# A change to a kernel

A Trainium2 kernel in Tile. Each change is traced through the code before it is run; then its result is given, and at the end why.

## The inputs

From the reference program:

~~~python
D_MODEL = 2048
BATCH = 1
SEQ = 512
DEPTH = 2
EXPAND = 2
D_INNER = EXPAND * D_MODEL
CONV_K = 4
EPS = 1e-6
LRU_WIDTH = D_INNER // 2
LRU_BLOCKS = 16
LRU_BLOCK = LRU_WIDTH // LRU_BLOCKS
LRU_C = 8.0
MLSTM_WIDTH = D_INNER - LRU_WIDTH
MLSTM_HEADS = 4
MLSTM_DV = MLSTM_WIDTH // MLSTM_HEADS
MLSTM_DQK = MLSTM_DV // 2
MLSTM_CHUNK = 64
MLSTM_GATE_IN = MLSTM_HEADS * (2 * MLSTM_DQK + MLSTM_DV)
EVEN_IN = LRU_WIDTH + MLSTM_WIDTH + D_INNER
SSD_HEADDIM = 64
SSD_HEADS = D_INNER // SSD_HEADDIM
SSD_GROUPS = 8
SSD_HPG = SSD_HEADS // SSD_GROUPS
SSD_STATE = 128
SSD_CHUNK = 128
SSD_CONV_DIM = D_INNER + 2 * SSD_GROUPS * SSD_STATE
SSD_IN = D_INNER + SSD_CONV_DIM + SSD_HEADS
N_EVEN = (DEPTH + 1) // 2
N_ODD = DEPTH // 2
kernel_name = "hybrid_rglru_mlstm_ssd_trunk"
~~~

The reference program's inputs, by name, type and shape:

~~~text
x: float32 [1, 512, 2048]
e_norm: float32 [1, 2048]
e_w_in: float32 [1, 2048, 8192]
e_conv_l_w: float32 [1, 4, 2048]
e_conv_l_b: float32 [1, 2048]
e_lru_wa: float32 [1, 16, 128, 128]
e_lru_ba: float32 [1, 2048]
e_lru_wx: float32 [1, 16, 128, 128]
e_lru_bx: float32 [1, 2048]
e_lru_lam: float32 [1, 2048]
e_conv_m_w: float32 [1, 4, 2048]
e_conv_m_b: float32 [1, 2048]
e_w_q: float32 [1, 4, 512, 256]
e_w_k: float32 [1, 4, 512, 256]
e_w_v: float32 [1, 4, 512, 512]
e_w_o: float32 [1, 4, 512, 512]
e_w_if: float32 [1, 4096, 8]
e_b_if: float32 [1, 8]
e_m_norm: float32 [1, 4, 512]
e_w_out: float32 [1, 4096, 2048]
o_norm: float32 [1, 2048]
o_w_in: float32 [1, 2048, 10304]
o_conv_w: float32 [1, 4, 6144]
o_conv_b: float32 [1, 6144]
o_dt_bias: float32 [1, 64]
o_a_log: float32 [1, 64]
o_d_skip: float32 [1, 64]
o_gnorm: float32 [1, 4096]
o_w_out: float32 [1, 4096, 2048]
final_norm: float32 [2048]
~~~

## The kernel

This version passes the check below.

~~~python
from contextlib import ExitStack
import numpy as np
import concourse.bass as bass
import concourse.tile as tile
from concourse import mybir
from concourse._compat import with_exitstack
F32 = mybir.dt.float32
F32R = mybir.dt.float32r
AF = mybir.ActivationFunctionType
ALU = mybir.AluOpType
PSUM = bass.MemoryType.PSUM
DRAM = bass.MemoryType.DRAM
P = 128
S = 512
D = 2048
KD = D // P
EPS = 1e-6
NH = 4
NG = 8
_W = [
    ("e_norm", 16),
    ("ident", 128), ("mask", 128), ("gsel", 36), ("o_norm", 16), ("f_norm", 16),
    ("cl_w", 64), ("cl_b", 16), ("ba", 16), ("bx", 16), ("lam", 16),
    ("cm_w", 64), ("cm_b", 16), ("m_norm", 16), ("b_i", 1), ("b_f", 1),
    ("oc_w", 192), ("oc_b", 48), ("dskip", 32), ("gnorm", 32),
    ("dt_b", 1), ("a_log", 1),
]
OFF = {}
_o = 0
for _n, _c in _W:
    OFF[_n] = (_o, _c)
    _o += _c
NPAR = _o
LAG = dict(P=6, rs=2, late=3, dtr=15, CB=5, xtr=4, st=3, yo=1, att_rs=3, vtr=2, aitr=12, num=4, pr=3)
QS = [(5, 10)] * (NG - 1) + [(3, 6)]
@with_exitstack
def trunk(ctx, tc, x_t, par, w_in0, w_qkvo, w_lru, w_if, w_out0, w_in1, w_out1, out):
    nc = tc.nc
    v, sc, gp, pe = nc.vector, nc.scalar, nc.gpsimd, nc.tensor
    MUL, ADD, SUB, MAX, MIN = ALU.mult, ALU.add, ALU.subtract, ALU.max, ALU.min
    cst = ctx.enter_context(tc.tile_pool(name="cst", bufs=1))
    wp = ctx.enter_context(tc.tile_pool(name="wp", bufs=3))
    pmm = ctx.enter_context(tc.tile_pool(name="pmm", bufs=3, space=PSUM))
    pax = ctx.enter_context(tc.tile_pool(name="pax", bufs=4, space=PSUM))
    pon = ctx.enter_context(tc.tile_pool(name="pon", bufs=1, space=PSUM))
    dr = ctx.enter_context(tc.tile_pool(name="dr", bufs=1, space=DRAM))
    def dma(o, i):
        return nc.sync.dma_start(o, i)
    prm = cst.tile([P, NPAR], F32, name="prm")
    def pc(name, j=0, n=1):
        o = OFF[name][0] + j
        return prm[:, o:o + n]
    ident = pc("ident", 0, 128)
    mask = pc("mask", 0, 128)
    eps = cst.tile([P, 1], F32, name="eps")
    v.memset(eps, EPS)
    ones_r = cst.tile([P, P], F32R, name="ones_r")
    ones = ones_r.bitcast(F32)
    r_bc = cst.tile([P, S], F32, name="r_bc")
    acc_t = cst.tile([P, KD, S], F32, name="acc")
    acc = [acc_t[:, k] for k in range(KD)]
    xh = [cst.tile([P, S], F32R, name=f"xh{k}") for k in range(KD)]
    xl = [cst.tile([P, S], F32R, name=f"xl{k}") for k in range(KD)]
    xpairs = list(zip(xh, xl))
    raws = [cst.tile([P, S + 3], F32, name=f"raw{i}") for i in range(2)]
    for t in raws:
        v.memset(t[:, 0:3], 0.0)
    raw_i = [0]
    def next_raw():
        raw_i[0] += 1
        return raws[raw_i[0] % len(raws)]
    gens = []
    def spawn(g):
        gens.append([0, g])
        step(gens[-1])
    def step(e):
        try:
            e[0] = next(e[1])
        except StopIteration:
            gens.remove(e)
    def tick():
        for e in list(gens):
            e[0] -= 1
            if e[0] <= 0:
                step(e)
    def drain():
        while gens:
            tick()
    def load_w(src, n=512, dst=None):
        with tc.high_priority(offset=3000):
            raw = wp.tile([P, 512], F32, tag="wraw", name="wraw")
            if dst is None:
                hi = wp.tile([P, 512], F32R, tag="whi", name="whi", bufs=4)
                lo = wp.tile([P, 512], F32R, tag="wlo", name="wlo", bufs=4)
            else:
                hi, lo = dst
            nc.sync.dma_start(raw[:, :n], src)
            sc.copy(hi[:, :n], raw[:, :n])
            v.tensor_tensor(lo[:, :n], raw[:, :n], hi[:, :n].bitcast(F32), op=SUB)
        return hi, lo
    def mm3(ps, w, mov, first, last):
        (wh, wl), (mh, ml) = w, mov
        pe.matmul(ps, wh, mh, start=first, stop=False)
        pe.matmul(ps, wh, ml, start=False, stop=False)
        pe.matmul(ps, wl, mh, start=False, stop=last)
    def proj(ps, chunks, mov):
        n = len(mov)
        i = 0
        for c, src in enumerate(chunks):
            hi, lo = load_w(src)
            for kk in range(4):
                ks = slice(kk * P, (kk + 1) * P)
                mm3(ps, (hi[:, ks], lo[:, ks]), mov[i], i == 0, i == n - 1)
                i += 1
            if c < len(chunks) - 1:
                tick()
    def split(hi, lo, src):
        sc.copy(hi, src)
        v.tensor_tensor(lo, src, hi.bitcast(F32), op=SUB)
    def mmt(name="mm"):
        return pmm.tile([P, S], F32, tag="mm", name=name)
    def axt(name="ax"):
        return pax.tile([P, S], F32, tag="ax", name=name)
    def recip(dst, src, w=S):
        for o in range(0, w, P):
            v.reciprocal(dst[:, o:o + P], src[:, o:o + P])
    def rstd(dst, ssq, n):
        hi, lo = st("rh", F32R), st("rl", F32R)
        split(hi, lo, ssq)
        yield LAG["rs"]
        ps = axt("rs")
        pe.matmul(ps, ones_r, hi, start=True, stop=False)
        pe.matmul(ps, ones_r, lo, start=False, stop=True)
        tmp = st("std")
        sc.activation(tmp, ps, AF.Sqrt, bias=eps, scale=1.0 / n)
        recip(dst, tmp)
    def log1p(dst, e, t1, t2):
        v.tensor_scalar(t1, e, 2.0, None, op0=ADD)
        v.reciprocal(t1, t1)
        v.tensor_tensor(t1, e, t1, op=MUL)
        v.tensor_tensor(t2, t1, t1, op=MUL)
        v.tensor_scalar(dst, t2, 1.0 / 15, 1.0 / 13, op0=MUL, op1=ADD)
        for c in (11, 9, 7, 5, 3, 1):
            v.tensor_tensor(dst, dst, t2, op=MUL)
            v.tensor_scalar(dst, dst, 1.0 / c, None, op0=ADD)
        v.scalar_tensor_tensor(dst, t1, 2.0, dst, op0=MUL, op1=MUL)
    def softplus(dst, x, s, t0, t1, t2):
        v.scalar_tensor_tensor(t0, x, -1.0, x, op0=MUL, op1=MAX)
        sc.activation(t0, t0, AF.Exp, scale=-1.0)
        log1p(dst, t0, t1, t2)
        v.tensor_scalar(t0, x, s, 0.0, op0=MUL, op1=MAX)
        v.tensor_tensor(dst, dst, t0, op=ADD)
    def evac(o, a, b, op):
        with tc.high_priority(offset=1000):
            v.tensor_tensor(o, a, b, op=op)
    def conv(dst, raw, w, b):
        sc.activation(dst, raw[:, 3:3 + S], AF.Identity, bias=b, scale=w[:, 3:4])
        for i in range(3):
            v.scalar_tensor_tensor(dst, raw[:, i:i + S], w[:, i:i + 1], dst, op0=MUL, op1=ADD)
    def prenorm(k, norm):
        sc.mul(xh[k], acc[k], pc(norm, k))
        v.scalar_tensor_tensor(xl[k], acc[k], pc(norm, k), xh[k].bitcast(F32), op0=MUL, op1=SUB)
    def sumsq(src, first, ssq, sq, eng=gp):
        if first:
            sc.activation(ssq, src, AF.Square)
        else:
            sc.activation(sq, src, AF.Square)
            eng.tensor_tensor(ssq, ssq, sq, op=ADD)
    def outproj(w_out, g, ys, js, done=None):
        for j in js:
            ps = mmt("po")
            proj(ps, [w_out[j, g]], ys)
            evac(acc[j], acc[j], ps, ADD)
            if done is not None:
                done(j)
            tick()
    def cols(w, j):
        return [w[j, c] for c in range(4)]
    qd = [dr.tile([2, P, S], F32, name=f"qd{h}") for h in range(NH)]
    kd = [dr.tile([2, P, S], F32, name=f"kd{h}") for h in range(NH)]
    vd = [dr.tile([P, 4, S], F32, name=f"vd{h}") for h in range(NH)]
    od = [dr.tile([4, P, S], F32, name=f"od{h}") for h in range(NH)]
    md = dr.tile([2 * NH, S], F32, name="md")
    pL0 = tc.tile_pool(name="L0", bufs=1)
    L0 = pL0.__enter__()
    sp = [L0, 7]
    def st(name="s", dt=F32):
        return sp[0].tile([P, S], dt, tag="s", name=name, bufs=sp[1])
    nlam = L0.tile([P, 16], F32, name="nlam")
    aiT = L0.tile([P, 16], F32, name="aiT")
    ln = [L0.tile([P, 16], F32, name=f"ln{i}") for i in range(3)]
    n0 = OFF["ident"][0]
    dma(prm[:, :n0], par[:, :n0])
    dma(acc_t[:, 0:1], x_t[:, 0:1])
    dma(acc_t[:, 1:2], x_t[:, 1:2])
    for k in range(2, KD, 2):
        dma(acc_t[:, k:k + 2], x_t[:, k:k + 2])
        if k == 4:
            dma(prm[:, n0:], par[:, n0:])
    for k in range(KD):
        prenorm(k, "e_norm")
    v.tensor_scalar(ones_r, mask, 0.0, 1.0, op0=MUL, op1=ADD)
    ssq0 = [st("ssq0"), st("ssq0b")]
    for k in range(KD):
        sumsq(acc[k], k < 2, ssq0[k % 2], None if k < 2 else st("sq"), gp if k % 2 else v)
    def yslot(name):
        return (L0.tile([P, S], F32R, tag="yh", name=name + "h", bufs=8),
                L0.tile([P, S], F32R, tag="yl", name=name + "l", bufs=8))
    pA = tc.tile_pool(name="A", bufs=1)
    PA = pA.__enter__()
    wif = PA.tile([P, 32, 8], F32, name="wif")
    dma(wif, w_if)
    ps_g = pon.tile([P, S], F32, tag="on", name="ps_g")
    v.memset(ps_g, 0.0)
    gcount = [0]
    def gate_mm(kt, rhs):
        for i in range(4):
            pe.matmul(ps_g[32 * i:32 * i + 8, :], wif[:, kt[i]], rhs[i],
                      start=(gcount[0] == 0), stop=(gcount[0] == 7), tile_position=(0, 32 * i))
        gcount[0] += 1
    for h in range(NH):
        xm, xc = [], []
        for t in range(4):
            j = 4 * h + t
            ps = mmt("xm")
            proj(ps, cols(w_in0, 16 + j), xpairs)
            if j == 0:
                v.tensor_tensor(ssq0[0], ssq0[0], ssq0[1], op=ADD)
                spawn(rstd(r_bc, ssq0[0], D))
                drain()
            raw = next_raw()
            evac(raw[:, 3:], ps, r_bc, MUL)
            m = yslot("xm")
            split(m[0], m[1], raw[:, 3:])
            xm.append(m)
            a = st("ca")
            conv(a, raw, pc("cm_w", 4 * j, 4), pc("cm_b", j))
            s = st("cs")
            sc.activation(s, a, AF.Sigmoid)
            v.tensor_tensor(a, a, s, op=MUL)
            c = yslot("xc")
            split(c[0], c[1], a)
            xc.append(c)
            tick()
            if j == 0:
                softplus(nlam, pc("lam", 0, 16), -1.0, *ln)
                v.tensor_scalar(nlam, nlam, -8.0, None, op0=MUL)
        zm = []
        for t in range(4):
            j = 4 * h + t
            ps = mmt("zm")
            proj(ps, cols(w_in0, 48 + j), xpairs)
            z = PA.tile([P, S], F32, tag="zm", name="zm", bufs=4)
            evac(z, ps, r_bc, MUL)
            s = st("zs")
            sc.activation(s, z, AF.Sigmoid)
            v.scalar_tensor_tensor(z, z, pc("m_norm", j), s, op0=MUL, op1=MUL)
            zm.append(z)
            tick()
        def vgen(vt, h, t):
            yield LAG["vtr"]
            pt = axt("vtr")
            for s in range(4):
                pe.transpose(pt[:, s * P:(s + 1) * P], vt[:, s * P:(s + 1) * P], ident)
            vn = PA.tile([P, 4, P], F32, tag="vn", name="vn", bufs=2)
            sc.copy(vn.rearrange("p a b -> p (a b)"), pt)
            dma(vd[h][:, :, t * P:(t + 1) * P], vn)
        def ggen(kt, rhs):
            yield 2
            gate_mm(kt, rhs)
        vts = []
        for t in range(4):
            ps = mmt("v")
            proj(ps, [w_qkvo[h, 4 + t]], xm)
            vt = PA.tile([P, S], F32, tag="vt", name="vt", bufs=5)
            sc.copy(vt, ps)
            vts.append(vt)
            spawn(vgen(vt, h, t))
            tick()
        spawn(ggen([16 + 4 * h + t for t in range(4)], vts))
        for t in range(4):
            ps = mmt("o")
            proj(ps, [w_qkvo[h, 8 + t]], xm)
            s = st("os")
            sc.activation(s, ps, AF.Sigmoid)
            v.tensor_tensor(zm[t], zm[t], s, op=MUL)
            dma(od[h][t], zm[t])
            tick()
        qk = []
        for t in range(4):
            ps = mmt("qk")
            proj(ps, [w_qkvo[h, t]], xc)
            q = PA.tile([P, S], F32, tag="qk", name="qk", bufs=4)
            if t < 2:
                sc.copy(q, ps)
                dma(qd[h][t], q)
            else:
                sc.activation(q, ps, AF.Copy, scale=1.0 / 16)
                dma(kd[h][t - 2], q)
            qk.append(q)
            tick()
        spawn(ggen([2 * h, 2 * h + 1, 8 + 2 * h, 9 + 2 * h], qk))
    def gates():
        g_s = st("gs")
        sc.copy(g_s, ps_g)
        yield 1
        pg = axt("pg")
        pe.matmul(pg[0:36], pc("gsel", 0, 36), g_s, start=True, stop=True)
        g_i, g_f, g_t0, g_t1, g_t2 = [st(f"g{i}")[0:4] for i in range(5)]
        g_G = st("gG")[0:4]
        v.tensor_scalar(g_i, pg[0:4], pc("b_i")[0:4], None, op0=ADD)
        sc.copy(g_f, pg[32:36])
        v.tensor_scalar(g_f, g_f, pc("b_f")[0:4], None, op0=ADD)
        softplus(g_G, g_f, -1.0, g_t0, g_t1, g_t2)
        for c in range(4):
            cs = slice(c * P, (c + 1) * P)
            v.tensor_tensor_scan(g_t0[:, cs], ones[0:4], g_G[:, cs],
                                 0.0 if c == 0 else g_t0[:, c * P - 1:c * P], op0=MUL, op1=ADD)
        v.tensor_tensor(g_i, g_i, g_t0, op=ADD)
        v.tensor_tensor_scan(g_t1, g_i, g_i, 0.0, op0=MAX, op1=MAX)
        v.tensor_tensor(g_t2, g_t0, g_t1, op=SUB)
        sc.activation(g_t2, g_t2, AF.Exp)
        dma(md[0:NH], g_t1)
        dma(md[NH:2 * NH], g_t2)
        yield LAG["aitr"]
        pt = axt("aitr")
        for s in range(4):
            pe.transpose(pt[:, 4 * s:4 * s + 4], g_i[:, s * P:(s + 1) * P], ident[0:4, 0:4])
        sc.copy(aiT, pt[:, 0:16])
    def lru_tile(j, out_y):
        ps = mmt("xl")
        proj(ps, cols(w_in0, j), xpairs)
        raw = next_raw()
        evac(raw[:, 3:], ps, r_bc, MUL)
        xc = PB.tile([P, S], F32, tag="xc", name="xc", bufs=2)
        conv(xc, raw, pc("cl_w", 4 * j, 4), pc("cl_b", j))
        ch = PB.tile([P, S], F32R, tag="ch", name="ch", bufs=1)
        cl = PB.tile([P, S], F32R, tag="cl", name="cl", bufs=1)
        split(ch, cl, xc)
        tick()
        psz = mmt("zl")
        proj(psz, cols(w_in0, 32 + j), xpairs)
        z = PB.tile([P, S], F32, tag="z", name="z", bufs=1)
        evac(z, psz, r_bc, MUL)
        spawn(lru_gates(j, xc, ch, cl, z, out_y))
        tick()
    def lru_gates(j, xc, ch, cl, z, out_y):
        yield LAG["pr"]
        wh, wl = load_w(w_lru[j], 256)
        pr, pi = axt("pr"), axt("pi")
        for b, pg in ((0, pr), (1, pi)):
            ws = slice(b * P, (b + 1) * P)
            mm3(pg, (wh[:, ws], wl[:, ws]), (ch, cl), True, True)
        r = st("r")
        i = st("i")
        s = st("zs")
        sc.activation(r, pr, AF.Sigmoid, bias=pc("ba", j))
        sc.activation(i, pi, AF.Sigmoid, bias=pc("bx", j))
        sc.activation(s, z, AF.Sigmoid)
        v.tensor_tensor(z, z, s, op=MUL)
        v.tensor_tensor(i, i, xc, op=MUL)
        v.tensor_scalar(r, r, nlam[:, j:j + 1], None, op0=MUL)
        a = st("a")
        sc.activation(a, r, AF.Exp)
        sc.activation(r, r, AF.Tanh, scale=-1.0)
        a2 = st("a2")
        sc.activation(a2, a, AF.Square)
        v.scalar_tensor_tensor(r, a2, 1.0, r, op0=ADD, op1=MUL)
        sc.activation(r, r, AF.Sqrt)
        v.tensor_tensor(i, i, r, op=MUL)
        v.tensor_tensor_scan(r, a, i, 0.0, op0=MUL, op1=ADD)
        v.tensor_tensor(r, r, z, op=MUL)
        y = yslot("yl")
        split(y[0], y[1], r)
        out_y.append(y)
    def attention(h, out_y):
        def at(name):
            return PB.tile([P, S], F32, tag="at", name=name, bufs=6)
        q = [at("q") for _ in range(2)]
        k = [at("k") for _ in range(2)]
        for t in range(2):
            dma(q[t], qd[h][t])
            dma(k[t], kd[h][t])
        M, em = at("M"), at("em")
        dma(M, md[h].partition_broadcast(P))
        dma(em, md[NH + h].partition_broadcast(P))
        yield LAG["P"]
        pt = []
        for j in range(4):
            n = S - j * P
            p = PB.tile([P, n], F32, tag=f"P{j}", name="Pt", bufs=1)
            v.tensor_scalar(p, M[:, j * P:], aiT[:, 4 * j + h:4 * j + h + 1], 0.0, op0=SUB, op1=MAX)
            sc.activation(p, p, AF.Exp, scale=-1.0)
            gp.tensor_tensor(p[:, :P], p[:, :P], mask, op=MUL)
            pt.append(p)
        yield 1
        for j in range(4):
            n = S - j * P
            ps = axt("S")
            for t in range(2):
                pe.matmul(ps[:, :n], k[t][:, j * P:(j + 1) * P], q[t][:, j * P:],
                          start=(t == 0), stop=(t == 1))
            v.tensor_tensor(pt[j], pt[j], ps[:, :n], op=MUL)
            if j == 1:
                yield 1
        psum = st("psum")
        sc.copy(psum, pt[0])
        for j in range(1, 4):
            gp.tensor_tensor(psum[:, j * P:], psum[:, j * P:], pt[j], op=ADD)
        yield LAG["num"]
        hs = []
        for t in range(4):
            pn = axt("num")
            V = PB.tile([P, 4, P], F32, tag="V", name="V", bufs=2)
            dma(V, vd[h][:, :, t * P:(t + 1) * P])
            for j in range(4):
                pe.matmul(pn[:, j * P:], V[:, j], pt[j], start=(j == 0), stop=(j == 3))
            if t == 0:
                pd = axt("den")
                pe.matmul(pd, ones, psum, start=True, stop=True)
                ad = st("ad")
                sc.activation(ad, pd, AF.Abs)
                v.tensor_tensor(em, em, ad, op=MAX)
                recip(em, em)
                ssq = st("ssq")
            hh = at("h")
            v.tensor_tensor(hh, pn, em, op=MUL)
            hs.append(hh)
            sumsq(hh, t == 0, ssq, None if t == 0 else st("sq"))
            yield 1
        yield LAG["att_rs"]
        yield from rstd(ssq, ssq, S)
        for t in range(4):
            og = PB.tile([P, S], F32, tag="og", name="og", bufs=1)
            dma(og, od[h][t])
            v.tensor_tensor(og, og, ssq, op=MUL)
            v.tensor_tensor(hs[t], hs[t], og, op=MUL)
            y = yslot("ym")
            split(y[0], y[1], hs[t])
            out_y.append(y)
    drain()
    pA.__exit__(None, None, None)
    pB = tc.tile_pool(name="B", bufs=1)
    PB = pB.__enter__()
    spawn(gates())
    for g in range(4):
        yl, ym = [], []
        for t in range(4):
            lru_tile(4 * g + t, yl)
            if t == 0:
                spawn(attention(g, ym))
        while len(ym) < 4:
            tick()
        ssq1 = st("ssq1") if g == 3 else None
        def last(j):
            prenorm(j, "o_norm")
            sumsq(acc[j], j == 0, ssq1, None if j == 0 else st("sq"))
        outproj(w_out0, 4 + g, ym, range(KD))
        assert len(yl) == 4
        outproj(w_out0, g, yl, range(KD), done=last if g == 3 else None)
    dad = dr.tile([64, S], F32, name="dad")
    ed = dr.tile([64, S], F32, name="ed")
    dcd = dr.tile([64, 2], F32, name="dcd")
    ps = mmt("dt")
    proj(ps, cols(w_in1, 80), xpairs)
    spawn(rstd(r_bc, ssq1, D))
    drain()
    pB.__exit__(None, None, None)
    pL0.__exit__(None, None, None)
    L1 = ctx.enter_context(tc.tile_pool(name="L1", bufs=1))
    sp[0], sp[1] = L1, 6
    def lt(tag, bufs=1, shape=(P, S), dt=F32):
        return L1.tile(list(shape), dt, tag=tag, name=tag, bufs=bufs)
    dasT, dtT, dwT = [lt(n, shape=(P, 4, 64)) for n in ("dasT", "dtT", "dwT")]
    dcb = lt("dcb", shape=(P, 64, 2))
    na = lt("na", shape=(P, 1))[0:64]
    dc = lt("dc", shape=(P, 2))[0:64]
    def dtgen():
        d0 = st("d0")[0:64]
        dt = st("dt")[0:64]
        t0, t1, t2 = st("t0")[0:64], st("t1")[0:64], st("t2")[0:64]
        v.tensor_tensor(d0, ps[0:64], r_bc[0:64], op=MUL)
        v.tensor_scalar(d0, d0, pc("dt_b")[0:64], None, op0=ADD)
        softplus(dt, d0, 1.0, t0, t1, t2)
        sc.activation(na, pc("a_log")[0:64], AF.Exp)
        v.tensor_scalar(na, na, -1.0, None, op0=MUL)
        v.tensor_scalar(t0, dt, na, None, op0=MUL)
        for c in range(4):
            cs = slice(c * P, (c + 1) * P)
            v.tensor_tensor_scan(d0[:, cs], ones[0:64], t0[:, cs], 0.0, op0=MUL, op1=ADD)
            sc.activation(t1[:, cs], d0[:, cs], AF.Exp, scale=-1.0, bias=d0[:, (c + 1) * P - 1:(c + 1) * P])
        dma(dad, d0)
        sc.activation(t2, d0, AF.Exp)
        dma(ed, t2)
        v.tensor_copy(dc, t2.rearrange("p (c l) -> p c l", l=P)[:, 1:3, P - 1])
        dma(dcd, dc)
        dma(dcb.rearrange("p a b -> p (a b)"), dcd.rearrange("a b -> (a b)").partition_broadcast(P))
        v.tensor_tensor(t1, t1, dt, op=MUL)
        yield LAG["dtr"]
        for src, dst in ((d0, dasT), (dt, dtT), (t1, dwT)):
            pt = axt("dtr")
            for c in range(4):
                pe.transpose(pt[:, c * 64:(c + 1) * 64], src[:, c * P:(c + 1) * P], ident[0:64, 0:64])
            sc.copy(dst.rearrange("p a b -> p (a b)"), pt[:, 0:256])
    def yslot1(name):
        return lt("yh", 6, dt=F32R), lt("yl", 6, dt=F32R)
    def xbc(j, dst):
        ps = mmt("xbc")
        proj(ps, cols(w_in1, 32 + j), xpairs)
        raw = next_raw()
        evac(raw[:, 3:], ps, r_bc, MUL)
        conv(dst, raw, pc("oc_w", 4 * j, 4), pc("oc_b", j))
        s = st("xs")
        sc.activation(s, dst, AF.Sigmoid)
        v.tensor_tensor(dst, dst, s, op=MUL)
    def bcgen(G):
        Bt, Ct = G["Bt"], G["Ct"]
        CB, Bn = lt("CB", shape=(P, 4, P)), lt("Bn", shape=(P, 3 * P))
        G["CB"], G["Bn"] = CB, Bn
        yield LAG["CB"]
        ps = axt("CB")
        for c in range(4):
            cs = slice(c * P, (c + 1) * P)
            pe.matmul(ps[:, cs], Bt[:, cs], Ct[:, cs], start=True, stop=True)
        v.tensor_tensor(CB, ps.rearrange("p (c l) -> p c l", l=P),
                        mask.unsqueeze(1).to_broadcast([P, 4, P]), op=MUL)
        ps = axt("Btr")
        for c in range(3):
            cs = slice(c * P, (c + 1) * P)
            pe.transpose(ps[:, cs], Bt[:, cs], ident)
        sc.copy(Bn, ps[:, :3 * P])
    def pair(G, t, xs):
        Ct, CB, Bn = G["Ct"], G["CB"], G["Bn"]
        j = 4 * G["g"] + t
        h0 = 2 * j
        pts = []
        dabs = []
        for e in range(2):
            dab = lt("dab", 2)
            dma(dab, dad[h0 + e].partition_broadcast(P))
            dabs.append(dab)
        E = lt("E", 1)
        dma(E[0:64], ed[h0].partition_broadcast(64))
        dma(E[64:128], ed[h0 + 1].partition_broadcast(64))
        yield LAG["xtr"]
        ps = axt("xtr")
        for c in range(4):
            cs = slice(c * P, (c + 1) * P)
            pe.transpose(ps[:, cs], xs[:, cs], ident)
        p4 = ps.rearrange("p (c h d) -> p c h d", h=2, d=64)
        xdt = lt("xdt", 2, (P, 4, P))
        xw = lt("xw", 2, (P, 3, P))
        v.tensor_tensor(xw.rearrange("p c (h d) -> p c h d", d=64), p4[:, 0:3],
                        dwT[:, 0:3, h0:h0 + 2].unsqueeze(3).to_broadcast([P, 3, 2, 64]), op=MUL)
        v.tensor_tensor(xdt.rearrange("p c (h d) -> p c h d", d=64), p4,
                        dtT[:, :, h0:h0 + 2].unsqueeze(3).to_broadcast([P, 4, 2, 64]), op=MUL)
        for e in range(2):
            pt = lt("Pt", 2, (P, 4, P))
            for c in range(4):
                v.tensor_scalar(pt[:, c], dabs[e][:, c * P:(c + 1) * P], dasT[:, c, h0 + e:h0 + e + 1], 0.0,
                                op0=SUB, op1=MIN)
            sc.activation(pt, pt, AF.Exp)
            v.tensor_tensor(pt, pt, CB, op=MUL)
            pts.append(pt)
        yield LAG["st"]
        pst = axt("st")
        for c in range(3):
            cs = slice(c * P, (c + 1) * P)
            pe.matmul(pst[:, cs], Bn[:, cs], xw[:, c], start=True, stop=True)
        Sx = lt("Sx", 1, (P, 3, P))
        sc.copy(Sx[:, 0], pst[:, 0:P])
        for c in (1, 2):
            v.tensor_tensor(Sx[:, c].rearrange("p (h d) -> p h d", d=64),
                            Sx[:, c - 1].rearrange("p (h d) -> p h d", d=64),
                            dcb[:, h0:h0 + 2, c - 1].unsqueeze(2).to_broadcast([P, 2, 64]), op=MUL)
            v.tensor_tensor(Sx[:, c], Sx[:, c], pst[:, c * P:(c + 1) * P], op=ADD)
        pd = axt("yd")
        for c in range(4):
            for e in range(2):
                pe.matmul(pd[e * 64:(e + 1) * 64, c * P:(c + 1) * P], xdt[:, c, e * 64:(e + 1) * 64],
                          pts[e][:, c], start=True, stop=True)
        v.scalar_tensor_tensor(xs, xs, pc("dskip", j), pd, op0=MUL, op1=ADD)
        yield LAG["yo"]
        po = axt("yo")
        for c in range(1, 4):
            cs = slice(c * P, (c + 1) * P)
            pe.matmul(po[:, cs], Sx[:, c - 1], Ct[:, cs], start=True, stop=True)
        v.tensor_tensor(E[:, P:], E[:, P:], po[:, P:], op=MUL)
        v.tensor_tensor(xs[:, P:], xs[:, P:], E[:, P:], op=ADD)
        G["y"][t] = xs
    def ztile(G, t):
        j = 4 * G["g"] + t
        ps = mmt("z")
        proj(ps, cols(w_in1, j), xpairs)
        z = lt("z", 1)
        evac(z, ps, r_bc, MUL)
        s = st("zs")
        sc.activation(s, z, AF.Sigmoid)
        v.tensor_tensor(z, z, s, op=MUL)
        def fin():
            while G["y"][t] is None:
                yield 1
            y = G["y"][t]
            v.tensor_tensor(y, y, z, op=MUL)
            if t == 0:
                G["ssq"] = lt("ssq")
            sumsq(y, t == 0, G["ssq"], None if t == 0 else st("sq"))
            G["n"] += 1
        spawn(fin())
    def late(G):
        while G["n"] < 4:
            yield 1
        yield LAG["late"] if G["g"] < NG - 1 else 1
        ssq = G["ssq"]
        yield from rstd(ssq, ssq, S)
        for t in range(4):
            y = G["y"][t]
            v.scalar_tensor_tensor(y, y, pc("gnorm", 4 * G["g"] + t), ssq, op0=MUL, op1=MUL)
            if G["g"] == NG - 1 and t >= 2:
                p = xpairs[KD - 4 + t]
            else:
                p = yslot1("y")
            split(p[0], p[1], y)
            G["out"].append(p)
    spawn(dtgen())
    prev = None
    for g in range(NG):
        G = dict(g=g, y=[None] * 4, n=0, out=[])
        G["Bt"], G["Ct"] = lt("Bt"), lt("Ct")
        xbc(32 + g, G["Bt"])
        tick()
        xbc(40 + g, G["Ct"])
        spawn(bcgen(G))
        tick()
        def q(lo, hi):
            if prev is not None and hi > lo:
                assert len(prev["out"]) == 4
                outproj(w_out1, prev["g"], prev["out"], range(lo, hi))
        for t in range(4):
            xs = lt("xs", 5)
            xbc(4 * g + t, xs)
            spawn(pair(G, t, xs))
            tick()
            if t == 1:
                q(0, QS[g][0])
        for t in range(4):
            ztile(G, t)
            tick()
            if t == 1:
                q(*QS[g])
        spawn(late(G))
        q(QS[g][1], KD)
        prev = G
    drain()
    wl = [load_w(w_out1[j, NG - 1], dst=xpairs[j] if j < KD - 2 else None) for j in range(KD)]
    H = S // 2
    for hf in range(2):
        hs = slice(hf * H, (hf + 1) * H)
        ssq = st("ssq2")[:, :H]
        for j in range(KD):
            pst = mmt("po")
            for kk in range(4):
                ks = slice(kk * P, (kk + 1) * P)
                y = prev["out"][kk]
                mm3(pst[:, :H], (wl[j][0][:, ks], wl[j][1][:, ks]), (y[0][:, hs], y[1][:, hs]), kk == 0, kk == 3)
            a = acc[j][:, hs]
            evac(a, a, pst[:, :H], ADD)
            sumsq(a, j == 0, ssq, None if j == 0 else st("sq")[:, :H])
            sc.mul(a, a, pc("f_norm", j))
        r = r_bc[:, hs]
        ps = axt("rs")
        pe.matmul(ps[:, :H], ones, ssq, start=True, stop=True)
        std = st("std")[:, :H]
        sc.activation(std, ps[:, :H], AF.Sqrt, bias=eps, scale=1.0 / D)
        recip(r, std, H)
        for j in range(KD):
            a = acc[j][:, hs]
            (gp if j in (2, 3, 6, 7, 11) else v).tensor_tensor(a, a, r, op=MUL)
            if j % 4 == 3:
                dma(out[hf, :, j - 3:j + 1], acc_t[:, j - 3:j + 1, hs])
def _cm(vec):
    return np.ascontiguousarray(vec.reshape(-1, P).T)
def _wpack(w, nch):
    k, n = w.shape
    return np.ascontiguousarray(
        w.reshape(nch, 4, P, n // P, P).transpose(3, 0, 2, 1, 4)).reshape(n // P, nch, P, 4 * P)
def _taps(w):
    t, c = w.shape
    return np.ascontiguousarray(w.reshape(t, c // P, P).transpose(2, 1, 0)).reshape(P, -1)
def _col(vec, at=0):
    o = np.zeros((P, 1), np.float32)
    o[at:at + vec.shape[0], 0] = vec
    return o
def _pack(i):
    i = {k: np.asarray(a) for k, a in i.items()}
    gsel = np.zeros((P, 36), np.float32)
    for b in range(4):
        for c in range(2 * NH):
            gsel[32 * b + c, c if c < NH else 32 + c - NH] = 1.0
    par = {
        "ident": np.eye(P, dtype=np.float32),
        "mask": np.triu(np.ones((P, P), np.float32)),
        "gsel": gsel,
        "e_norm": _cm(i["e_norm"][0]), "o_norm": _cm(i["o_norm"][0]), "f_norm": _cm(i["final_norm"]),
        "cl_w": _taps(i["e_conv_l_w"][0]), "cl_b": _cm(i["e_conv_l_b"][0]),
        "ba": _cm(i["e_lru_ba"][0]), "bx": _cm(i["e_lru_bx"][0]), "lam": _cm(i["e_lru_lam"][0]),
        "cm_w": _taps(i["e_conv_m_w"][0]), "cm_b": _cm(i["e_conv_m_b"][0]),
        "m_norm": _cm(i["e_m_norm"][0].reshape(-1)),
        "b_i": _col(i["e_b_if"][0, :NH]), "b_f": _col(i["e_b_if"][0, NH:]),
        "oc_w": _taps(i["o_conv_w"][0]), "oc_b": _cm(i["o_conv_b"][0]),
        "dskip": _cm(np.repeat(i["o_d_skip"][0], 64)), "gnorm": _cm(i["o_gnorm"][0]),
        "dt_b": _col(i["o_dt_bias"][0]), "a_log": _col(i["o_a_log"][0]),
    }
    par = np.concatenate([par[n] for n, _ in _W], axis=1)
    w_if = i["e_w_if"][0].reshape(32, P, 2 * NH).transpose(1, 0, 2)
    qkvo = np.stack([
        np.concatenate([_wpack(i[n][0, h], 1)[:, 0] for n in ("e_w_q", "e_w_k", "e_w_v", "e_w_o")])
        for h in range(NH)])
    w1 = i["o_w_in"][0]
    w1 = np.concatenate([w1, np.zeros((D, 64), np.float32)], axis=1)
    return {
        "x_t": np.ascontiguousarray(i["x"][0].T.reshape(KD, P, S).transpose(1, 0, 2)),
        "par": np.ascontiguousarray(par),
        "w_in0": _wpack(i["e_w_in"][0], 4),
        "w_qkvo": np.ascontiguousarray(qkvo),
        "w_lru": np.concatenate([i["e_lru_wa"][0], i["e_lru_wx"][0]], axis=2),
        "w_if": np.ascontiguousarray(w_if),
        "w_out0": _wpack(i["e_w_out"][0], 8),
        "w_in1": _wpack(w1, 4),
        "w_out1": _wpack(i["o_w_out"][0], 8),
    }
def kernel(**inputs):
    import concourse.bacc as bacc
    from concourse.bass_utils import run_bass_kernel_spmd
    packed = _pack(inputs)
    nc = bacc.Bacc("TRN2", target_bir_lowering=False, num_devices=1)
    arrays, args = {}, []
    for name, a in packed.items():
        arrays[f"in_{name}_dram"] = a
        args.append(nc.dram_tensor(f"in_{name}_dram", a.shape, F32, kind="ExternalInput").ap())
    args.append(nc.dram_tensor("out_0_dram", (2, P, KD, S // 2), F32, kind="ExternalOutput").ap())
    with tile.TileContext(nc) as tc:
        trunk(tc, *args)
    r = run_bass_kernel_spmd(nc, [arrays], core_ids=[0])
    o = r.results[0]["out_0_dram"]
    return np.ascontiguousarray(o.transpose(0, 3, 2, 1)).reshape(1, S, D)
~~~

## The check

Each version is built for the chip and then run in the instruction-level simulator with its race detector on. The run must end, and the outputs must be finite and agree with the reference within bounds. A version can fail by a data race, a semaphore race, a deadlock, NaN or inf, wrong values, a read of memory that it has not written, or a refusal by the build. The simulator fills memory that was never written with NaN and refuses most reads of bytes that still belong to an earlier tile. Tile gives a tile its slot at its first write; tiles of one tag take their slots in the order in which the code first writes them, while other ready work may be reordered; a deadlock over slots is found when the kernel is built.

## Change 1, to the kernel above

~~~diff
--- before.py
+++ after.py
@@ -31,7 +31,7 @@
     OFF[_n] = (_o, _c)
     _o += _c
 NPAR = _o
-LAG = dict(P=6, rs=2, late=3, dtr=15, CB=5, xtr=4, st=3, yo=1, att_rs=3, vtr=2, aitr=12, num=4, pr=3)
+LAG = dict(P=4, rs=2, late=3, dtr=15, CB=5, xtr=4, st=3, yo=1, att_rs=3, vtr=2, aitr=12, num=4, pr=3)
 QS = [(5, 10)] * (NG - 1) + [(3, 6)]
 @with_exitstack
 def trunk(ctx, tc, x_t, par, w_in0, w_qkvo, w_lru, w_if, w_out0, w_in1, w_out1, out):
@@ -300,6 +300,7 @@
             qk.append(q)
             tick()
         spawn(ggen([2 * h, 2 * h + 1, 8 + 2 * h, 9 + 2 * h], qk))
+    ready = []
     def gates():
         g_s = st("gs")
         sc.copy(g_s, ps_g)
@@ -327,6 +328,7 @@
         for s in range(4):
             pe.transpose(pt[:, 4 * s:4 * s + 4], g_i[:, s * P:(s + 1) * P], ident[0:4, 0:4])
         sc.copy(aiT, pt[:, 0:16])
+        ready.append(True)
     def lru_tile(j, out_y):
         ps = mmt("xl")
         proj(ps, cols(w_in0, j), xpairs)
@@ -385,6 +387,8 @@
         dma(M, md[h].partition_broadcast(P))
         dma(em, md[NH + h].partition_broadcast(P))
         yield LAG["P"]
+        while not ready:
+            yield 1
         pt = []
         for j in range(4):
             n = S - j * P
@@ -446,9 +450,9 @@
     for g in range(4):
         yl, ym = [], []
         for t in range(4):
-            lru_tile(4 * g + t, yl)
             if t == 0:
                 spawn(attention(g, ym))
+            lru_tile(4 * g + t, yl)
         while len(ym) < 4:
             tick()
         ssq1 = st("ssq1") if g == 3 else None
~~~

### Trace

1. The hunks in order.
 - `LAG` changes `P` from 6 to 4: the count of ticks between attention's first DMAs and its `Pt` tiles.
 - `ready = []` is a new Python list, not device memory.
 - `ready.append(True)` comes after gates' `sc.copy(aiT, pt[:, 0:16])`.
 - `while not ready: yield 1` comes after `yield LAG["P"]` in attention, before the reads of `aiT`.
 - In the group loop, `spawn(attention(g, ym))` moves above `lru_tile(4 * g + t, yl)` at t == 0. It touches tag `at` (6 slots), and `qd`, `kd`, `md` in DRAM.

2. How generators advance. `spawn` appends and calls `step` at once, so code up to the first `yield` is emitted at the spawn. Each later part needs a `tick()`. One `lru_tile` holds 3 ticks in the first `proj`, 1 after `split`, 3 in the second `proj`, and 1 at its end: 8 in all.

3. Does the smaller lag let `aiT` be read before it is written? `spawn(gates())` emits `sc.copy(g_s, ps_g)` and stops at `yield 1`. Tick 1 runs the middle part and stops at `yield LAG["aitr"]`, 12. Tick 13 emits the transposes and the `aiT` copy, then sets `ready`. Attention 0 wakes at tick 4, finds `ready` empty and polls once per tick. `gates` stands earlier in `gens`, and `tick` walks `list(gens)`, so in tick 13 gates finishes first and attention then emits `v.tensor_scalar(p, M..., aiT...)`. The `while not ready` line closes this for group 0; for groups 1 to 3 the list is already filled.

4. Which bytes do attention's first DMAs need? Before its first yield it emits `dma(q[t], qd[h][t])`, `dma(k[t], kd[h][t])`, `dma(M, md[h].partition_broadcast(P))` and `dma(em, md[NH + h].partition_broadcast(P))`. The `qd` and `kd` writes were traced in the earlier head loop, for all four heads, so those are present.

5. Who writes `md`? Only `dma(md[0:NH], g_t1)` and `dma(md[NH:2 * NH], g_t2)`, both in gates after its `yield 1`. They are emitted at tick 1. In the old order, `lru_tile(0, yl)` ran first with 8 ticks, so the writes preceded the reads.
 In the new order at g=0, t=0 the sequence is: `spawn(gates())` emits the `g_s` copy; `yl, ym = [], []`; `spawn(attention(0, ym))`. No `tick()` lies between. The reads of `md[0]` and `md[4]` are therefore traced before any write of `md`.

6. Could a dependency repair that order? Dependencies come from the traced access history, so a read with no earlier write gets no edge from a writer. The later gates DMA is a write after that read, and gets ordered behind it instead. The `ready` test stands after the DMAs and only delays the use of `M` and `em`, not their fill. `md` is a fresh tile of the DRAM pool, with no other writer, so head 0 fetches 512 values of each row from unwritten bytes. This is a failure on every schedule.

7. Groups 1 to 3. By then gates has long written `md`, so `md[1..3]` and `md[5..7]` are valid. Group 1 attention wakes at tick 4 of its own count, makes `Pt` at 4, the two score parts at 5 and 6, `num` at 18 to 21, then 22, 25 and 27. That fits inside the 32 ticks of four LRU tiles.

8. Does group 0 still fill `ym` and `yl`? Attention 0: 13 for `Pt`, 14 and 15 for scores, 27 to 30 for `num`, 31, 34, and 36 for the outputs. `while len(ym) < 4: tick()` supplies ticks 33 to 36. `lru_gates` for j=3 is spawned after tick 31 and finishes at 34, so `assert len(yl) == 4` holds.

9. Does an early spawn tie up the `at` slots? q, k, M and em take all six. The previous group's `hs` tiles had their last reads emitted in `split(y[0], y[1], hs[t])` before `ym` reached 4. The new first writes wait on reads already in the trace, and nothing among those waits on the new tiles. No slot cycle appears.

10. Weighing. The one fault found is the fill of `M` and `em` for head 0 from `md` before its writes. It is met at the first attention DMA, ahead of any NaN in arithmetic. The version is expected to fail as a read of never-written memory. Whether the builder itself objects to reading a tile that has not been written yet is not shown by the printed lines; that leaves a smaller chance of a build refusal, or of NaN being reported first.

Verdict before the run: it reads memory that it has not written, or goes out of bounds (chance of passing: 3 in 100).

### Result

The version produced NaN or inf.

~~~text
NonfiniteError: md_130 has 65536 nan elements, 100%
~~~

## Trying a fix

Steps 5 and 6 found this: `md_130` is the DRAM tile `md`, and 65536 is 128 x 512, one row broadcast by `partition_broadcast(P)` for head 0. A repair needs the fill held until gates writes `md`, with `aiT` still guarded and later prefetches kept.

~~~diff
--- before.py
+++ after.py
@@ -324,4 +324,5 @@
         dma(md[0:NH], g_t1)
         dma(md[NH:2 * NH], g_t2)
+        ready.append(True)
         yield LAG["aitr"]
         pt = axt("aitr")
@@ -385,8 +386,10 @@
             dma(k[t], kd[h][t])
         M, em = at("M"), at("em")
+        while not ready:
+            yield 1
         dma(M, md[h].partition_broadcast(P))
         dma(em, md[NH + h].partition_broadcast(P))
         yield LAG["P"]
-        while not ready:
+        while len(ready) < 2:
             yield 1
         pt = []
~~~

In tick 1 gates writes `md` and appends once; attention 0, later in `gens`, then emits both reads. The second append at tick 13 still guards `aiT`. Groups 1 to 3 never wait. The earlier attention shifts the `s` tiles: `ssq`, `rh` and `rl` beside at most four from `lru_gates` make 7, exactly the slot count. The six `at` tiles also just fit, so a slot deadlock is the remaining, small risk. Chance of passing: 92 in 100.

The patched version passed the check.

The run confirms that the patch cures the fault, and that the forecast's slot risk did not come true; the patched version was not run on a chip. Both `md` loads of head 0 now follow their writers, with no more order than they need. The patch gives up only that head's fill of `M` and `em` at the spawn, which it moves to tick 1; the early spawn, the `P` of 4 and the prefetches of groups 1 to 3 stay.

## Why change 1 failed

The rule that decides the case comes from the code and from Tile's dependency tracking: a load traced before its writer gets no edge from it. In the kernel before the change, the eight ticks of `lru_tile` stood between `spawn(gates())` and the first attention, so the writes of `md` were traced before the loads. A chip would be harmed too (not run): head 0 would load stale DRAM contents.

The trace in hindsight. The cause was right, decided by steps 5 and 6; only the form was misjudged. Step 10 expected the report to be "a read of never-written memory", but the check reported NaN in the operand read. Its "at the first attention DMA" is inexact: the four loads of `q` and `k`, from written `qd` and `kd`, are traced before the load of `M`.

Step 7's "`num` at 18 to 21, then 22, 25 and 27" is false: score parts at 5 and 6 plus lag 4 give 10 to 13, then 14, 17 and 19.

Step 8's "27 to 30 for `num`, 31, 34, and 36" is false: 15 + 4 gives 19 to 22, then 23, 26 and 28. Its "supplies ticks 33 to 36" is also false: the loop runs no tick, and the LRU gates of j = 3 finish at tick 34, inside the first `outproj`. The patched version keeps these ticks, since head 0 still makes `Pt` at tick 13.

The result settles step 10's doubt whether the build would refuse the kernel.

To carry over. When a generator's spawn is moved earlier, check everything it emits, before its first `yield` and in the later parts that move with it, its loads from DRAM included, against the tick at which the producer's writes are traced; a flag tested after those loads does not protect them.
